# A change to a kernel

A Trainium2 kernel in Tile. Each change is traced through the code before it is run; then its result is given, and at the end why.

## The inputs

From the reference program:

~~~python
D_MODEL = 2048
BATCH = 1
SEQ = 256
DEPTH = 1
EPS = 1e-6
BLOCK = 128
NEG_INF = -1e30
MLA_HEADS = 8
MLA_NOPE = 128
MLA_ROPE = 64
MLA_V = 128
MLA_Q_RANK = 512
MLA_KV_RANK = 256
MLA_QK = MLA_NOPE + MLA_ROPE
ROPE_THETA = 10000.0
SWA_HEADS = 16
SWA_KV_HEADS = 2
SWA_HD = 64
SWA_GROUP = SWA_HEADS // SWA_KV_HEADS
WINDOW = 128
N_BUCKETS = 32
MAX_DISTANCE = 128
PEER_HEADS = 8
PEER_NKEYS = 128
PEER_N = PEER_NKEYS * PEER_NKEYS
PEER_DQ = 256
PEER_TOPK = 16
PEER_CHUNK = 64
MLA_OUT = MLA_HEADS * MLA_V
SWA_OUT = SWA_HEADS * SWA_HD
MIX_WIDTH = MLA_OUT + SWA_OUT
IN_SPLITS = (MLA_Q_RANK, MLA_KV_RANK, MLA_ROPE, SWA_HEADS * SWA_HD, SWA_KV_HEADS * SWA_HD, SWA_KV_HEADS * SWA_HD)
IN_COLS = sum(IN_SPLITS)
GRID_W = 64
DA_HEADS = 4
DA_HEAD_DIM = 128
DA_WIDTH = DA_HEADS * 2 * DA_HEAD_DIM
Q_BLOCK = 128
NA_HEADS = 8
NA_HEAD_DIM = 128
NA_WIDTH = NA_HEADS * NA_HEAD_DIM
NA_KH_MAX = 8
NA_KW = 16
D_FF = 4 * D_MODEL
N_BRANCHES = 2
IN_COLS_2 = sum(IN_SPLITS_2)
def setup_inputs(seed=0):
    out = dict(first_inputs(seed))
    for name, value in second_inputs(seed + 1).items():
        if name != "x":
            out[name + "_2"] = value
    return out
def setup_inputs(seed=0):
    import zlib
    import numpy as np
    out = dict(_drawn_inputs(seed))
    spreads = {}
    factors = {'swa_sinks': 2.759, 'lam_k1_2': 64.0, 'na_rpb_2': 4.796, 'lam_k2_2': 3.724}
    for name, (base, spread) in spreads.items():
        noise = np.random.default_rng([zlib.crc32(name.encode()), seed]).standard_normal(out[name].shape)
        drawn = base * np.exp(spread * noise) if base else spread * noise
        out[name] = __import__('jax').numpy.asarray(drawn.astype(out[name].dtype))
    for name, factor in factors.items():
        out[name] = (out[name] * factor).astype(out[name].dtype)
    return out
~~~

## The kernel

This version passes the check below. Parts that the changes do not touch are left out, as marked.

~~~python
from contextlib import ExitStack
import numpy as np
import concourse.bass as bass
import concourse.tile as tile
from concourse import mybir
F32 = mybir.dt.float32
F32R = mybir.dt.float32r
BF16 = mybir.dt.bfloat16
I32 = mybir.dt.int32
U32 = mybir.dt.uint32
AF = mybir.ActivationFunctionType
ALU = mybir.AluOpType
AX = mybir.AxisListType
PSUM = bass.MemoryType.PSUM
DRAM = bass.MemoryType.DRAM
P = 128
S = 256
D = 2048
EPS = 1e-6
NEG = -1e30
NBLK = 128
N0 = 64
NPARK = 36
TPB = 4
W_IN_COLS = [(1856, 256), (832, 512), (1344, 512), (512, 320), (0, 512)]
# ... lines 26 to 37 stand in the diff
    0x3dcccccd, 0x3d99940e, 0x3d6655c3, 0x3d2cba15, 0x3d0186e2, 0x3cc24350, 0x3c91ad39, 0x3c5a7bf1,
    0x3c23d70a, 0x3bf5b9b0, 0x3bb8449c, 0x3b8a2e77, 0x3b4f3e37, 0x3b1b690d, 0x3ae91528, 0x3aaec98e,
    0x3a83126f, 0x3a44948c, 0x3a136a16, 0x39dd1726, 0x39a5cb5f, 0x3978a814, 0x393a7753, 0x390bd472,
], np.uint32).view(np.float32)
INV_FREQ_2 = np.array([
    0x3f800000, 0x3f5dafd7, 0x3f3ff911, 0x3f263de0, 0x3f0ff59a, 0x3ef953cf, 0x3ed7e89b, 0x3ebaf81b,
    0x3ea1e89b, 0x3e8c3504, 0x3e72d423, 0x3e5247ed, 0x3e361887, 0x3e1db040, 0x3e088d77, 0x3dec7fd6,
# ... lines 45 to 50 left out
], np.uint32).view(np.float32)
PACK = {}
def _pack_columns():
    c = 0
    for name, n in [("g1", 16), ("gqa", 4), ("gkva", 2), ("gout", 16), ("g2", 16), ("gpre", 16), ("gmlp", 16),
# ... lines 56 to 61 left out
class HL:
    def __init__(self, his, los, per):
        self.his, self.los, self.per = his, los, per
    def hi(self, k):
        return self.his[k // self.per][:, k % self.per, :]
    def lo(self, k):
        return self.los[k // self.per][:, k % self.per, :]
    def from_k(self, n):
        return HL(self.his[n // self.per:], self.los[n // self.per:], self.per)
class Net:
# ... lines 72 to 77 left out
    def col(self, name, k=0, n=1):
        c = PACK[name][0] + k
        return self.pack[:, c:c + n]
    def unit(self, src, n):
        nc = self.nc
        raw = self.stream.tile([P, 1024], F32, name="raw")
        nc.sync.dma_start(raw[:, :n], src)
        hi = self.stream.tile([P, 1024], F32R, name="hi")
        nc.scalar.activation(hi[:, :n], raw[:, :n], AF.Copy)
# ... lines 87 to 89 left out
    def bank(self, tag="mm"):
        t = self.psum.tile([P, 512], F32, name=tag, tag=tag, bufs={"mm": 4, "tr": 2, "at": 2}[tag])
        return t
    def linear(self, x, nk, src, widths, evac, base=0, k0=0, ktot=None, lat0=0, fill=None):
        mm = self.nc.tensor.matmul
        ktot = ktot or nk
        off = base
        for c, n in enumerate(widths):
            ps = [self.bank(), self.bank()]
            for j in range(nk // 2):
                o = off + (k0 // 2 + j) * P * 2 * n
                hi, lo = self.unit(src[o:o + P * 2 * n].rearrange("(p f) -> p f", p=P), 2 * n)
                for kk in range(2):
                    k = 2 * j + kk
                    wh, wl = hi[:, kk * n:(kk + 1) * n], lo[:, kk * n:(kk + 1) * n]
                    for t in range(2):
                        o = ps[t][:, :n]
                        sh = x.hi(lat0 + k)[:, t * P:(t + 1) * P]
                        sl = x.lo(lat0 + k)[:, t * P:(t + 1) * P]
                        mm(o, sh, wh, start=(k == 0), stop=False)
                        mm(o, sh, wl, start=False, stop=False)
                        mm(o, sl, wh, start=False, stop=(k == nk - 1))
                if fill is not None:
                    fill(c * (nk // 2) + j)
            off += P * ktot * n
            for t in range(2):
                evac(c, t, ps[t][:, :n])
    def split_t(self, src, ks, x, gain=None, tag="tr"):
        nc = self.nc
        ks = list(ks)
        for i in range(0, len(ks), 2):
            tr = self.bank(tag)
            for j, k in enumerate(ks[i:i + 2]):
                for t in range(2):
                    nc.tensor.transpose(tr[:, j * 256 + t * P:j * 256 + (t + 1) * P], src(t, k), self.ident)
            for j, k in enumerate(ks[i:i + 2]):
                v = tr[:, j * 256:(j + 1) * 256]
                if gain is None:
                    nc.scalar.activation(x.hi(k), v, AF.Copy)
                    nc.vector.tensor_tensor(x.lo(k), v, x.hi(k).bitcast(F32), op=ALU.subtract)
                else:
                    g = gain(k)
                    nc.scalar.activation(x.hi(k), v, AF.Copy, scale=g)
                    nc.vector.scalar_tensor_tensor(x.lo(k), v, g, x.hi(k).bitcast(F32),
# ... lines 134 to 143 stand in the diff
        jv = j[:, :n]
        if len(src.shape) == 3:
            jv = jv.rearrange("p (a b) -> p a b", a=src.shape[1])
        self.nc.scalar.activation(jv, src, AF.Square, accum_out=out)
    def bcast(self, pool, src, n, name):
        t = pool.tile([P, n], F32, name=name)
        self.nc.gpsimd.dma_start(t, bass.AP(tensor=src.tensor, offset=src.offset, ap=[[0, P], [1, n]]))
        return t
    def run(self):
        nc, tc, ctx, a = self.nc, self.tc, self.ctx, self.a
        self.const = ctx.enter_context(tc.tile_pool(name="const", bufs=1, reuse_waits="tile"))
        self.junk = ctx.enter_context(tc.tile_pool(name="junkp", bufs=1, reuse_waits="tile"))
        self.stream = ctx.enter_context(tc.tile_pool(name="stream", bufs=3, reuse_waits="tile"))
        self.psum = ctx.enter_context(tc.tile_pool(name="ps", bufs=1, space=PSUM))
        self.dram = ctx.enter_context(tc.tile_pool(name="dr", bufs=1, space=DRAM))
        const = self.const
        self.pack = const.tile([P, PACK_W], F32, name="pack")
        self.mhalf = const.tile([P, 32], F32, name="mhalf")
        nc.vector.memset(self.mhalf, -0.5)
        ip = const.tile([P, P], F32, name="ip")
        nc.gpsimd.iota(ip, pattern=[[1, P]], base=0, channel_multiplier=-1, allow_small_or_imprecise_dtypes=True)
        self.ident = const.tile([P, P], F32, name="ident")
        nc.vector.tensor_scalar(self.ident, ip, 0.0, None, op0=ALU.is_equal)
        self.iota = const.tile([P, P], F32, name="iota")
        nc.gpsimd.iota(self.iota, pattern=[[1, P]], base=0, channel_multiplier=0,
                       allow_small_or_imprecise_dtypes=True)
        self.hD = self.dram.tile([2, P, D], F32, name="hD")
        self.h2D = self.dram.tile([2, P, D], F32, name="h2D")
        self.xp_stack = ExitStack()
        self.xp = self.xp_stack.enter_context(tc.tile_pool(name="xtp", bufs=1, side="right", reuse_waits="tile"))
        self.block1()
        self.peer_blocks()
        self.block2()
    def load_rows(self, dst, src):
        for hf in range(2):
            for t in range(2):
                self.nc.gpsimd.dma_start(dst[:, t, hf * 1024:(hf + 1) * 1024], src[t][:, hf * 1024:(hf + 1) * 1024])
    def xt_tiles(self, pool, **kw):
        his, los = [], []
        for i in range(2):
            hi = pool.tile([P, 8, S], F32R, name=f"xh{i}", **kw)
            his.append(hi)
            lo = pool.tile([P, 8, S], F32R, name=f"xl{i}", **kw)
            los.append(lo)
        return HL(his, los, 8)
    def rope_tables(self, pool, posf):
        nc = self.nc
        ang = pool.tile([P, 2, 32], F32, name="ang")
        for t in range(2):
            nc.vector.tensor_scalar(ang[:, t], self.col("invf", 0, 32), posf[:, t:t + 1], None, op0=ALU.mult)
        magic = 12582912.0
        k = pool.tile([P, 2, 32], F32, name="rk")
        nc.vector.tensor_scalar(k, ang, float(1.0 / (2.0 * np.pi)), magic, op0=ALU.mult, op1=ALU.add)
        nc.vector.tensor_scalar(k, k, magic, None, op0=ALU.subtract)
        c1 = np.float32(6.28125)
        c2 = np.uint32(np.float32(2.0 * np.pi - float(c1)).view(np.uint32) & np.uint32(0xFFFFF000)).view(np.float32)
        c3 = np.float32(2.0 * np.pi - float(c1) - float(c2))
        r = pool.tile([P, 2, 32], F32, name="rr")
        nc.vector.scalar_tensor_tensor(r, k, -float(c1), ang, op0=ALU.mult, op1=ALU.add)
        nc.vector.scalar_tensor_tensor(r, k, -float(c2), r, op0=ALU.mult, op1=ALU.add)
# ... lines 204 to 208 left out
        nc.scalar.activation(sh, r, AF.Sin, scale=0.5)
# ... lines 210 to 215 left out
    def t5_bias(self, pool, s8, posf, prow):
        nc = self.nc
        w = s8("t5w", [P, 7, P])
        n, acc, posrow, prev = w[:, 0:2], w[:, 2:4], w[:, 4:6].rearrange("p a b -> p (a b)"), w[:, 6]
# ... lines 220 to 229 left out
        nc.vector.tensor_scalar(acc, n, 16.0, None, op0=ALU.min)
# ... lines 231 to 252 left out
        for pc in range(4):
            both = s8("t5oh", [P, 2, 16 * P], BF16)
# ... lines 255 to 263 left out
        def look(g, pc):
            for u in range(2):
# ... lines 266 to 272 left out
                nc.vector.tensor_reduce(bm[c0 // P][:, :, c0 % P:c0 % P + 8],
                                        ps[:, :384].rearrange("p (c r h) -> p h c r", c=8, r=3, h=16),
                                        axis=AX.X, op=ALU.add)
        def mask(b):
# ... lines 277 to 280 left out
            for i, w in enumerate(wide):
                src = bm[1][:, 8 * i:8 * i + 8]
                nc.gpsimd.affine_select(w[:, :, 0:P], src, pattern=[[0, 8], [1, P]],
                                        compare_op=ALU.is_gt, fill=NEG, base=0, channel_multiplier=-1)
                nc.gpsimd.affine_select(w[:, :, P:2 * P], src, pattern=[[0, 8], [-1, P]],
                                        compare_op=ALU.is_ge, fill=NEG, base=0, channel_multiplier=1)
        steps = [(look, g, pc) for g in range(2) for pc in range(4)] + [(mask, 0)]
        steps += [(look, g, pc) for g in range(2, 4) for pc in range(4)] + [(mask, 1)]
        return bm[0], wide, steps
    def rope_apply(self, pool, out, x, t1, t2, heads, half):
# ... lines 291 to 293 left out
        x1, x2 = x[:, :, 0:half], x[:, :, half:2 * half]
        b = lambda ap: ap[:, None, :].to_broadcast([P, heads, half])
        nc.vector.tensor_tensor(out[:, :, 0:half], x1, b(t1[0]), op=ALU.mult)
        nc.vector.tensor_tensor(tmp[:, :, 0:half], x2, b(t2[0]), op=ALU.mult)
        nc.vector.tensor_tensor(out[:, :, half:2 * half], x2, b(t1[1]), op=ALU.mult)
        nc.vector.tensor_tensor(tmp[:, :, half:2 * half], x1, b(t2[1]), op=ALU.mult)
        nc.vector.tensor_tensor(out[:, :, 0:half], out[:, :, 0:half], tmp[:, :, 0:half], op=ALU.subtract)
        nc.vector.tensor_tensor(out[:, :, half:2 * half], out[:, :, half:2 * half], tmp[:, :, half:2 * half],
                                op=ALU.add)
    def block1(self):
# ... lines 304 to 306 left out
        with ExitStack() as c1:
            bp = c1.enter_context(tc.tile_pool(name="b1", bufs=1, reuse_waits="tile"))
            wk = c1.enter_context(tc.tile_pool(name="b1w", bufs=2, reuse_waits="tile"))
            ar = c1.enter_context(tc.tile_pool(name="ar", bufs=1, reuse_waits="tile"))
            def s8(name, shape, dt=F32):
                t = ar.tile(shape, dt, name=name, tag="s8", bufs=SLOTS)
                return t
            def x8(name, shape, tag):
# ... lines 315 to 318 left out
            for t in range(2):
                r = s8(f"xr{t}", [P, D])
                xr.append(r)
# ... lines 322 to 330 left out
            self.split_t(lambda t, k: xr[t][:, k * P:(k + 1) * P], range(16), x, lambda k: self.col("g1", k))
            ss1 = bp.tile([P, 2, 4], F32, name="ss1")
            for t in range(2):
                for c in range(4):
                    self.sumsq(ss1[:, t, c:c + 1], xr[t][:, c * 512:(c + 1) * 512], 512)
            ss1s = bp.tile([P, 2], F32, name="ss1s")
            nc.vector.tensor_reduce(ss1s, ss1, axis=AX.X, op=ALU.add)
            r1 = self.rstd(bp, ss1s, 2, D, "r1")
            qlat = bp.tile([P, 2, 512], F32, name="qlat")
            kvl = bp.tile([P, 2, 320], F32, name="kvl")
            kvs = bp.tile([P, 2, 256], F32, name="kvs")
            qs = s8("qs", [P, 2, 1024])
            def ev_in(c, t, ps):
                dst = [kvs[:, t], qs[:, t, 0:512], qs[:, t, 512:1024], kvl[:, t], qlat[:, t]][c]
                nc.scalar.activation(dst, ps, AF.Copy, scale=r1[:, t:t + 1])
# ... lines 346 to 362 stand in the diff
            self.tri = bp.tile([P, 2 * P], F32, name="tri")
            nc.vector.memset(self.tri, 0.0)
            nc.gpsimd.affine_select(self.tri[:, P:2 * P], self.tri[:, P:2 * P], pattern=[[-1, P]],
# ... lines 366 to 421 stand in the diff
                ss = bp.tile([P, 2, 2], F32, name="ssg" + nm)
                for t in range(2):
                    for c in range(2):
                        self.sumsq(ss[:, t, c:c + 1], o[:, t, c * 512:(c + 1) * 512], 512)
                sg = bp.tile([P, 2], F32, name="sg" + nm)
                nc.vector.tensor_reduce(sg, ss, axis=AX.X, op=ALU.add)
                r = self.rstd(bp, sg, 2, 1024, "rg" + nm)
                for t in range(2):
                    nc.vector.tensor_scalar(o[:, t], o[:, t], r[:, t:t + 1], None, op0=ALU.mult)
                m = HL([s8("mh" + nm, [P, 8, S], F32R)], [s8("ml" + nm, [P, 8, S], F32R)], 8)
                self.split_t(lambda t, k: o[:, t, k * P:(k + 1) * P], range(8), m, lambda k: self.col("gout", k0 + k))
                return m
            def ev_o1(c, t, ps):
                hv = hr[t][:, c * 512:(c + 1) * 512]
                nc.vector.tensor_tensor(hv, ps, hv, op=ALU.add)
            def ev_o2(c, t, ps):
                hv = hr[t][:, c * 512:(c + 1) * 512]
                nc.vector.tensor_tensor(hv, ps, hv, op=ALU.add)
                self.sumsq(self.ss2[:, t, c:c + 1], hv, 512)
                nc.gpsimd.dma_start(self.hD[t][:, c * 512:(c + 1) * 512], hv)
                if t == 1:
                    self.split_t(lambda t, k: hr[t][:, k * P:(k + 1) * P], range(4 * c, 4 * c + 4), self.hx,
                                 lambda k: self.col("g2", k))
            m = group(osw, "s", 8)
            for t in range(2):
# ... lines 447 to 455 stand in the diff
            self.hx = self.xt_tiles(self.xp)
            self.ss2 = self.const.tile([P, 2, 4], F32, name="ss2")
            self.linear(m, 8, a["w_out"], [512] * 4, ev_o2, k0=0, ktot=16)
    def mla_tables(self, bp, posf):
        nc, a = self.nc, self.a
        cos, sin = self.rope_tables(bp, posf)
        gq = self.bcast(bp, a["mla_q_gain"], 192, "gq")
        gk = self.bcast(bp, a["mla_k_gain"], 192, "gk")
        gqk = bp.tile([P, 1], F32, name="gqk")
        nc.vector.tensor_tensor(gqk, self.col("gq_n"), self.col("gk_n"), op=ALU.mult)
        tabs = {}
        for nm, g in (("q", gq), ("k", gk)):
            tt = bp.tile([P, 2, 4, 32], F32, name="rt" + nm)
            for t in range(2):
                g1, g2 = g[:, 128:160], g[:, 160:192]
                nc.gpsimd.tensor_tensor(tt[:, t, 0], g1, cos[:, t], op=ALU.mult)
                nc.gpsimd.tensor_tensor(tt[:, t, 1], g2, cos[:, t], op=ALU.mult)
                nc.gpsimd.tensor_tensor(tt[:, t, 2], g2, sin[:, t], op=ALU.mult)
# ... lines 474 to 489 stand in the diff
        qsT = s8("qsT", [P, 8, S])
# ... lines 491 to 524 stand in the diff
            kn = P * (b + 1)
            hb = 512 // kn
            if "z" not in acc:
                acc["z"] = wk.tile([P, 8], F32, name="z")
            z = acc["z"]
            ps = self.bank("tr")
            for i, hh in enumerate(h0 + j for j in gr):
                hf = slice(64 * (hh % 2), 64 * (hh % 2) + 64)
                nc.tensor.matmul(ps[:, i * kn:(i + 1) * kn], qsT[hf, hh // 2, b * P:(b + 1) * P],
                                 ksT[hf, hh // 8, 0:kn], start=True, stop=True)
            sb = wk.tile([P, 512], F32, name="sb", bufs=SB)
            sv = sb.rearrange("p (a b) -> p a b", a=hb)
            if b == 0:
                bv = bias0[:, h0 + gr.start:h0 + gr.stop:2]
            else:
                bv = bias1[h0 // 8][:, gr.start:gr.stop:2]
            nc.vector.scalar_tensor_tensor(sv, ps.rearrange("p (a b) -> p a b", a=hb), 0.125, bv,
                                           op0=ALU.mult, op1=ALU.add)
            sm = wk.tile([P, 3, 8], F32, name="sm", bufs=3)
            mx, nm, es = sm[:, 0, :hb], sm[:, 1, :hb], sm[:, 2, :hb]
            nc.vector.tensor_reduce(mx, sv, axis=AX.X, op=ALU.max)
            sl = sink[:, h0 + gr.start:h0 + gr.stop:2]
# ... lines 547 to 550 left out
            for i, j in enumerate(gr):
                nc.scalar.activation(sb[:, i * kn:(i + 1) * kn], sb[:, i * kn:(i + 1) * kn], AF.Exp,
                                     bias=nm[:, i:i + 1], accum_out=z[:, j:j + 1])
            zv = z[:, gr.start:gr.stop:2]
            nc.vector.tensor_tensor(zv, zv, es, op=ALU.add)
            return sb
        def turn(it, sb):
            return self.p_transpose(wk, sb, 4)
        def values(it, pT):
            b, h0, gr, acc, last = it
            if "po" not in acc:
                acc["po"] = self.bank("at")
            po, z = acc["po"], acc["z"]
            for i, j in enumerate(gr):
                for kb in range(b + 1):
                    nc.tensor.matmul(po[:, j * 64:(j + 1) * 64],
                                     pT[:, (i * (b + 1) + kb) * P:(i * (b + 1) + kb + 1) * P],
                                     kvs[:, kb, 128 + (h0 // 8) * 64:128 + (h0 // 8) * 64 + 64],
                                     start=(kb == 0), stop=(kb == b))
            if last:
                nc.vector.reciprocal(z, z)
# ... lines 572 to 584 stand in the diff
        knT = x8("knT", [P, 8, S], "xl0")
        peT = x8("peT", [P, 2, 4, S], "xh1")
        qpT, kpT = peT[:, 0], peT[:, 1]
        sq_r, pes = [], []
        for t in range(2):
            pes.append(s8(f"pe{t}", [P, 2, 8, 64]))
        tq, tk = tabs["q"], tabs["k"]
        def kprep(t):
            kt = kv[t]
            kpe = kvl[:, t, None, 256:320]
            ssk = wk.tile([P, 8], F32, name="ssk")
            sq2 = s8("sq2", [P, 8, 128])
            nc.gpsimd.tensor_tensor(sq2, kt[:, :, 0:128], kt[:, :, 0:128], op=ALU.mult)
            nc.vector.tensor_reduce(ssk, sq2, axis=AX.X, op=ALU.add)
            sspe = wk.tile([P, 1], F32, name="sspe")
            self.sumsq(sspe, kvl[:, t, 256:320], 64)
            nc.vector.tensor_scalar(ssk, ssk, sspe[:, 0:1], None, op0=ALU.add)
            rk = self.rstd(wk, ssk, 8, 192, "rkk")
            kpr = wk.tile([P, 1, 64], F32, name="kpr")
            self.rope_apply(wk, kpr, kpe, (tk[:, t, 0], tk[:, t, 1]), (tk[:, t, 2], tk[:, t, 3]), 1, 32)
            nc.gpsimd.tensor_tensor(pes[t][:, 1], kpr.to_broadcast([P, 8, 64]),
                                    rk[:, :, None].to_broadcast([P, 8, 64]), op=ALU.mult)
            nc.gpsimd.tensor_tensor(kt[:, :, 0:128], kt[:, :, 0:128], rk[:, :, None].to_broadcast([P, 8, 128]),
                                    op=ALU.mult)
        def qprep(t):
            qt = q[t]
            ssq = wk.tile([P, 8], F32, name="ssq")
            sq = s8("sq", [P, 8, 192])
            nc.gpsimd.tensor_tensor(sq, qt, qt, op=ALU.mult)
            nc.vector.tensor_reduce(ssq, sq, axis=AX.X, op=ALU.add)
            rq = self.rstd(wk, ssq, 8, 192, "rq")
            sc = bp.tile([P, 8], F32, name=f"scq{t}")
            nc.vector.tensor_scalar(sc, rq, float(192 ** -0.5), None, op0=ALU.mult)
            sq_r.append(sc)
            self.rope_apply(wk, pes[t][:, 0], qt[:, :, 128:192], (tq[:, t, 0], tq[:, t, 1]),
                            (tq[:, t, 2], tq[:, t, 3]), 8, 32)
        def turn_q(t, i):
            tr = self.bank("tr")
            for j in range(4):
                nc.tensor.transpose(tr[:, j * P:(j + 1) * P], q[t][:, i + j, 0:128], self.ident)
            nc.scalar.activation(qnT[:, i:i + 4, t * P:(t + 1) * P], tr.rearrange("p (a b) -> p a b", a=4), AF.Copy,
                                 scale=gqk[:, 0:1])
        def turn_k(t, i):
            tr = self.bank("tr")
            for j in range(4):
                nc.tensor.transpose(tr[:, j * P:(j + 1) * P], kv[t][:, i + j, 0:128], self.ident)
            nc.scalar.activation(knT[:, i:i + 4, t * P:(t + 1) * P], tr.rearrange("p (a b) -> p a b", a=4), AF.Copy)
        def turn_pe(t, w):
            tr = self.bank("tr")
            for j in range(4):
# ... lines 635 to 659 stand in the diff
            kn = P * (b + 1)
            hb = 512 // kn
            sc = sq_r[b]
            if "z" not in acc:
                acc["z"] = wk.tile([P, 8], F32, name="z")
            z = acc["z"]
            ps = self.bank("tr")
            for i, hh in enumerate(gr):
# ... lines 668 to 672 left out
            sb = wk.tile([P, 512], F32, name="sb", bufs=SB)
            sv = sb.rearrange("p (a b) -> p a b", a=hb)
            nc.vector.tensor_tensor(sv, ps.rearrange("p (a b) -> p a b", a=hb),
                                    self.tri[:, None, 2 * P - kn:2 * P].to_broadcast([P, hb, kn]), op=ALU.add)
            sm = wk.tile([P, 3, 8], F32, name="sm", bufs=3)
            mx, nm = sm[:, 0, :hb], sm[:, 1, :hb]
            nc.vector.tensor_reduce(mx, sv, axis=AX.X, op=ALU.max)
            nc.vector.scalar_tensor_tensor(nm, mx, -1.0, sc[:, gr.start:gr.stop:2], op0=ALU.mult, op1=ALU.mult)
            for i, j in enumerate(gr):
                nc.scalar.activation(sb[:, i * kn:(i + 1) * kn], sb[:, i * kn:(i + 1) * kn], AF.Exp,
                                     bias=nm[:, i:i + 1], scale=sc[:, j:j + 1], accum_out=z[:, j:j + 1])
            return sb
        def turn(it, sb):
            return self.p_transpose(wk, sb, 4)
        def values(it, pT):
            b, gr, acc, last = it
            if "po" not in acc:
                acc["po"] = [self.bank("at"), self.bank("at")]
            po, z = acc["po"], acc["z"]
            for i, j in enumerate(gr):
                for kb in range(b + 1):
                    nc.tensor.matmul(po[j // 4][:, (j % 4) * P:(j % 4 + 1) * P],
                                     pT[:, (i * (b + 1) + kb) * P:(i * (b + 1) + kb + 1) * P],
                                     kv[kb][:, j, 128:256], start=(kb == 0), stop=(kb == b))
            if last:
                nc.vector.reciprocal(z, z)
                for i in range(2):
                    nc.vector.tensor_tensor(
                        oml[:, b, i * 512:(i + 1) * 512].rearrange("p (h d) -> p h d", d=128),
                        po[i].rearrange("p (h d) -> p h d", d=128),
                        z[:, 4 * i:4 * i + 4, None].to_broadcast([P, 4, 128]), op=ALU.mult)
        for b in range(2):
# ... lines 705 to 711 stand in the diff
        for i in range(n):
            nc.tensor.transpose(tr[:, i * P:(i + 1) * P], sb[:, i * P:(i + 1) * P], self.ident)
        pT = pool.tile([P, 512], F32, name="pT", tag=tag, bufs=6 if tag == "w5" else 2)
        nc.vector.tensor_copy(pT[:, :n * P], tr[:, :n * P])
        return pT
    def stat_block(self, x, src, out, nunit=2, fill=None):
        mm = self.nc.tensor.matmul
        nk = 8 * nunit
        for u in range(nunit):
            hi, lo = self.unit(src[u], 1024)
            for kk in range(8):
                k = 8 * u + kk
                wh, wl = hi[:, kk * P:(kk + 1) * P], lo[:, kk * P:(kk + 1) * P]
                mm(out, wh, x.hi(k), start=(k == 0), stop=False)
                mm(out, wh, x.lo(k), start=False, stop=False)
                mm(out, wl, x.hi(k), start=False, stop=(k == nk - 1))
                if fill is not None and k % 4 == 3:
                    fill(k // 4)
# ... lines 730 to 738 left out
    def peer_blocks(self):
        nc, tc, a = self.nc, self.tc, self.a
        with ExitStack() as c1:
# ... lines 742 to 748 left out
            with tc.tile_pool(name="rt", bufs=1, reuse_waits="tile") as rt:
# ... lines 750 to 758 left out
            with tc.tile_pool(name="gw", bufs=4, reuse_waits="tile") as gw:
                done = 0
                def onehots():
                    res = []
                    for tk in range(done, done + TPB):
# ... lines 764 to 768 left out
                        res.append((o2, o1))
# ... lines 770 to 782 left out
                for blk in range(NPARK, NBLK):
                    ps = self.bank()
                    if done < S:
                        gps = self.bank("at")
                        oh = onehots()
                        def fill(i):
                            nc.tensor.matmul(gps[:, i * P:(i + 1) * P], oh[i][0], oh[i][1], start=True, stop=True)
# ... lines 790 to 801 left out
            with tc.tile_pool(name="vb", bufs=2, reuse_waits="tile") as vb:
# ... lines 803 to 805 left out
    def rows_block(self, src, wh, wl, y, first, last):
        mm = self.nc.tensor.matmul
        units = []
        def half(hf, ts):
# ... lines 810 to 832 left out
        nc.vector.tensor_tensor(wl, src, wh.bitcast(F32), op=ALU.subtract)
# ... lines 834 to 840 left out
    def renorm(self, rt, r2, x):
        nc = self.nc
        tr = self.bank("tr")
# ... lines 844 to 856 left out
    def route(self, rt, x, i1T, i2T, gT):
        nc, a = self.nc, self.a
        s2 = rt.tile([P, 2], F32, name="s2")
        nc.vector.tensor_reduce(s2, self.ss2, axis=AX.X, op=ALU.add)
# ... lines 861 to 865 left out
        for cb in range(16):
# ... lines 867 to 883 left out
            if cb % 2 == 1:
                hd = cb // 2
# ... lines 886 to 899 left out
        gs = rt.tile([P, 2, 8, 16], F32, name="gsm")
# ... lines 901 to 905 left out
        nc.vector.tensor_reduce(zs, gsv, axis=AX.X, op=ALU.add)
# ... lines 907 to 909 left out
        for t in range(2):
            for w in range(2):
                for hh in range(0, 8, 2):
# ... lines 913 to 916 left out
                    src = sif[:, t].rearrange("p (h w) k -> p h w k", w=2)[:, hh:hh + 2, w]
# ... lines 918 to 920 left out
        tr = self.bank("tr")
# ... lines 922 to 932 left out
    def block2(self):
        nc, tc, a = self.nc, self.tc, self.a
        sm = self.ctx.enter_context(self.tc.tile_pool(name="b2s", bufs=1, reuse_waits="tile"))
        with ExitStack() as c1:
# ... lines 937 to 945 left out
            mp = c1.enter_context(tc.tile_pool(name="b2m", bufs=1, reuse_waits="tile"))
            mixed = mp.tile([P, 2, D], F32, name="mixed")
# ... lines 948 to 976 left out
        nc.vector.tensor_reduce(sy, ssy, axis=AX.X, op=ALU.add)
# ... lines 978 to 992 left out
        nc.vector.tensor_reduce(sz, ssz, axis=AX.X, op=ALU.add)
# ... lines 994 to 1032 left out
    def mix_in(self, c2, sm, sg, oax, onx):
# ... lines 1034 to 1051 left out
        nc.vector.tensor_reduce(sx, ssx, axis=AX.X, op=ALU.add)
        rx = self.rstd(sm, sx, 2, D, "rx")
        hp.close()
        bp = c2.enter_context(tc.tile_pool(name="b2", bufs=1, reuse_waits="tile"))
        wk = c2.enter_context(tc.tile_pool(name="b2w", bufs=2, reuse_waits="tile"))
# ... lines 1057 to 1061 left out
        ps = self.bank("at")
# ... lines 1063 to 1078 left out
        dst = [qaT, qaT, kaT, kaT, va, va, qnT, qnT, knT, knT, vn, vn]
        def ev(c, t, ps):
# ... lines 1081 to 1092 left out
            src = raw
            if c < 4:
                src = wk.tile([P, 4, P], F32, name="ro", tag="w5", bufs=6)
# ... lines 1096 to 1103 left out
            tr = self.bank("tr")
# ... lines 1105 to 1118 left out
        for hd in range(4):
# ... lines 1120 to 1150 left out
        on = {}
        for h0 in range(0, 8, 2):
# ... lines 1153 to 1176 left out
                o = wk.tile([P, 256], F32, name="on", tag="oo", bufs=3)
# ... lines 1178 to 1192 left out
def _na_bias(rpb):
    gw, kw, rows, khm = 64, 16, 4, 8
    col = np.arange(gw)
# ... lines 1196 to 1205 left out
def layout(i):
# ... lines 1207 to 1216 left out
    kp = lambda v: v.reshape(-1, P).T
# ... lines 1218 to 1267 left out
~~~

## The check

Each version is built for the chip and then run in the instruction-level simulator with its race detector on. The run must end, and the outputs must be finite and agree with the reference within bounds. A version can fail by a data race, a semaphore race, a deadlock, NaN or inf, wrong values, a read of memory that it has not written, or a refusal by the build. The simulator fills memory that was never written with NaN and refuses most reads of bytes that still belong to an earlier tile. Tile gives a tile its slot at its first write; tiles of one tag take their slots in the order in which the code first writes them, while other ready work may be reordered; a deadlock over slots is found when the kernel is built.

## Change 1, to the kernel above

~~~diff
--- before.py
+++ after.py
@@ -26,12 +26,15 @@
 W_IN_CHUNKS = [n for _, n in W_IN_COLS]
 SLOTS = 12
 T5_FROM = 10
-GAP1 = 2
-GAP2 = 0
+T5_STEP = 0.67
+PREP_A, TURN_A, PREP_B, TURN_B = 17, 20, 25, 28
+SWA_G = (22, 1.5, 31, 1.5)
+LAGS = (2, 3)
+KV_SPLIT, Q_SPLIT = 36, 41
+KPREP, KTURN = (44, 45), (47, 48)
+QPREP, QTURN = (50, 51), (52, 56)
+MLA_G = (54, 1, 58, 1)
 SB = 5
-LAG = 1
-KV_AT = 12
-Q_AT = 2
 T5_STEPS = [19, 21, 24, 27, 31, 35, 40, 46, 52, 59, 67, 77, 87, 99, 113]
 INV_FREQ_1 = np.array([
     0x3f800000, 0x3f3ff911, 0x3f0ff59a, 0x3ed7e89b, 0x3ea1e89b, 0x3e72d424, 0x3e361887, 0x3e088d77,
@@ -134,10 +137,14 @@
                                                    op0=ALU.mult, op1=ALU.subtract)
     def rstd(self, pool, ss, n, width, name):
         nc = self.nc
-        m = pool.tile([P, n], F32, name=name + "_m")
+        dims = list(n) if isinstance(n, tuple) else [n]
+        m = pool.tile([P] + dims, F32, name=name + "_m")
         nc.vector.tensor_scalar(m, ss, 1.0 / width, EPS, op0=ALU.mult, op1=ALU.add)
-        r = pool.tile([P, n], F32, name=name)
-        nc.gpsimd.tensor_tensor(r, m, self.mhalf[:, :n], op=ALU.pow)
+        r = pool.tile([P] + dims, F32, name=name)
+        half = self.mhalf[:, :int(np.prod(dims))]
+        if len(dims) == 2:
+            half = half.rearrange("p (a b) -> p a b", a=dims[0])
+        nc.gpsimd.tensor_tensor(r, m, half, op=ALU.pow)
         return r
     def sumsq(self, out, src, n):
         j = self.junk.tile([P, 512], BF16, name="junk")
@@ -346,17 +353,9 @@
             posf = bp.tile([P, 2], F32, name="posf")
             nc.vector.tensor_copy(posf, posi)
             bias0, bias1, steps = self.t5_bias(bp, s8, posf, prow)
-            def drive(gen, start=0, pace=lambda u: 1):
-                def fill(u):
-                    if u >= start:
-                        for _ in range(pace(u)):
-                            next(gen, None)
-                return fill
-            def t5_steps():
-                for f, *args in steps:
-                    f(*args)
-                    yield
-            t5 = t5_steps()
+            self.units, self.plan = 0, []
+            for i, (f, *args) in enumerate(steps):
+                self.at(T5_FROM + i * T5_STEP, f, *args)
             sink = self.bcast(bp, a["swa_sinks"], 16, "sink")
             gs = bp.tile([P, 1], F32, name="gs")
             nc.vector.tensor_tensor(gs, self.col("gsq"), self.col("gsk"), op=ALU.mult)
@@ -366,56 +365,57 @@
                                     compare_op=ALU.is_ge, fill=NEG, base=0, channel_multiplier=1)
             tabs, gqk = self.mla_tables(bp, posf)
             hr = []
-            self.linear(x, 16, a["w_in"], W_IN_CHUNKS[:3], ev_in, fill=drive(t5, T5_FROM, lambda u: 1 + u % 2))
+            swa = self.swa(bp, wk, s8, qs, kvs, gs, sink, bias0, bias1)
             def mixed():
-                yield from t5
+                for i in range(18):
+                    next(t5)
+                    if i >= T5_TWO and i % 2 == 0:
+                        continue
+                    if i == 17:
+                        next(swa)
+                        self.swa_prep[0]()
+                    yield
+                self.swa_prep[1]()
+                yield
                 yield from swa
-            swa = self.swa(bp, wk, s8, qs, kvs, gs, sink, bias0, bias1)
             mid = mixed()
+            def fill_in(u):
+                if u >= T5_FROM:
+                    next(mid, None)
+                if u == PREP_A:
+                    self.swa_prep[0]()
+            self.swa(bp, wk, s8, qs, kvs, gs, sink, bias0, bias1)
             ssa = bp.tile([P, 4], F32, name="ssa")
-            lat = HL([s8("lh", [P, 6, S], F32R)], [s8("ll", [P, 6, S], F32R)], 6)
-            def with_split(at, pace, *args):
-                def fill(u):
-                    for _ in range(pace(u)):
-                        next(mid, None)
-                    if u == at:
-                        self.split_t(*args, tag="at")
-                return fill
-            self.linear(x, 16, a["w_in"], W_IN_CHUNKS[3:], lambda c, t, ps: ev_in(c + 3, t, ps),
-                        base=D * sum(W_IN_CHUNKS[:3]),
-                        fill=with_split(KV_AT, lambda u: 1, lambda t, k: kvl[:, t, (k - 4) * P:(k - 3) * P], range(4, 6),
-                                        lat, lambda k: self.col("gkva", k - 4)))
-            for t in range(2):
-                self.sumsq(ssa[:, 2 + t:3 + t], kvl[:, t, 0:256], 256)
-            rkva = self.rstd(bp, ssa[:, 2:4], 2, 256, "rkva")
-            for t in range(2):
-                self.sumsq(ssa[:, t:t + 1], qlat[:, t], 512)
-            rqa = self.rstd(bp, ssa[:, 0:2], 2, 512, "rqa")
-            q = [s8(f"q{t}", [P, 8, 192]) for t in range(2)]
-            kv = [s8(f"kv{t}", [P, 8, 256]) for t in range(2)]
+            lat, q, kv, rk, osw_m = [], [], [], [], []
+            def kv_split():
+                lat.append(HL([s8("lh", [P, 6, S], F32R)], [s8("ll", [P, 6, S], F32R)], 6))
+                self.split_t(lambda t, k: kvl[:, t, (k - 4) * P:(k - 3) * P], range(4, 6), lat[0],
+                             lambda k: self.col("gkva", k - 4), tag="mm")
+                for t in range(2):
+                    self.sumsq(ssa[:, 2 + t:3 + t], kvl[:, t, 0:256], 256)
+                rk.append(self.rstd(bp, ssa[:, 2:4], 2, 256, "rkva"))
+            def q_split():
+                self.split_t(lambda t, k: qlat[:, t, k * P:(k + 1) * P], range(4), lat[0],
+                             lambda k: self.col("gqa", k), tag="mm")
+                for t in range(2):
+                    self.sumsq(ssa[:, t:t + 1], qlat[:, t], 512)
+                rk.append(self.rstd(bp, ssa[:, 0:2], 2, 512, "rqa"))
+            self.at(KV_SPLIT, kv_split)
+            self.at(Q_SPLIT, q_split)
+            self.linear(x, 16, a["w_in"], W_IN_CHUNKS, ev_in, fill=self.tick)
+            for t in range(2):
+                kv.append(s8(f"kv{t}", [P, 8, 256]))
+            for t in range(2):
+                q.append(s8(f"q{t}", [P, 8, 192]))
             def ev_q(c, t, ps):
                 nc.scalar.activation(q[t].rearrange("p h d -> p (h d)")[:, c * 512:(c + 1) * 512], ps, AF.Copy,
-                                     scale=rqa[:, t:t + 1])
+                                     scale=rk[1][:, t:t + 1])
             def ev_kv(c, t, ps):
                 nc.scalar.activation(kv[t].rearrange("p h d -> p (h d)")[:, c * 512:(c + 1) * 512], ps, AF.Copy,
-                                     scale=rkva[:, t:t + 1])
-            self.linear(lat, 2, a["w_kv_b"], [512] * 4, ev_kv, lat0=4,
-                        fill=with_split(Q_AT, lambda u: 1, lambda t, k: qlat[:, t, k * P:(k + 1) * P], range(4), lat,
-                                        lambda k: self.col("gqa", k)))
-            mla = self.mla(bp, wk, s8, x8, q, kv, kvl, tabs, gqk)
-            def kpart():
-                for r in mla:
-                    if r == "q":
-                        return
-                    yield
-            def both():
-                yield from mid
-                yield from kp
-            kp = kpart()
-            rest = both()
-            self.linear(lat, 4, a["w_q_b"], [512] * 3, ev_q, fill=drive(rest))
-            for _ in rest:
-                pass
+                                     scale=rk[0][:, t:t + 1])
+            self.linear(lat[0], 2, a["w_kv_b"], [512] * 4, ev_kv, lat0=4, fill=self.tick)
+            self.mla(bp, wk, s8, x8, q, kv, kvl, tabs, gqk)
+            self.linear(lat[0], 4, a["w_q_b"], [512] * 3, ev_q, fill=self.tick)
             osw = self.osw
             self.dump("osw", osw)
             def group(o, nm, k0):
@@ -447,9 +447,8 @@
                 r = s8(f"hr{t}", [P, D])
                 hr.append(r)
                 nc.gpsimd.dma_start(r, xrows[t])
-            self.linear(m, 8, a["w_out"], [512] * 4, ev_o1, k0=8, ktot=16, fill=drive(mla))
-            for _ in mla:
-                pass
+            self.linear(m, 8, a["w_out"], [512] * 4, ev_o1, k0=8, ktot=16, fill=self.tick)
+            self.flush(1000)
             oml = self.oml
             self.dump("oml", oml)
             m = group(oml, "m", 0)
@@ -474,16 +473,23 @@
                 nc.gpsimd.tensor_tensor(tt[:, t, 3], g1, sin[:, t], op=ALU.mult)
             tabs[nm] = tt
         return tabs, gqk
-    @staticmethod
-    def staged(items, stages):
-        n = len(stages)
-        state = [None] * len(items)
-        for i in range(len(items) + n - 1):
-            for j in range(n):
-                if 0 <= i - j < len(items):
-                    if stages[j]:
-                        state[i - j] = stages[j](items[i - j], state[i - j])
-            yield
+    def at(self, unit, step, *args):
+        self.plan.append((unit, len(self.plan), step, args))
+    def flush(self, unit):
+        due = sorted(p for p in self.plan if p[0] < unit)
+        self.plan = [p for p in self.plan if p[0] >= unit]
+        for _, _, step, args in due:
+            step(*args)
+    def tick(self, _):
+        self.units += 1
+        self.flush(self.units)
+    def staged(self, items, start, step, stages):
+        state = {}
+        def run(i, f):
+            state[i] = f(items[i], state.get(i))
+        for i in range(len(items)):
+            for lag, f in stages:
+                self.at(start + i * step + lag, run, i, f)
     def swa(self, bp, wk, s8, qs, kvs, gs, sink, bias0, bias1):
         nc = self.nc
         hd = lambda ap: ap.rearrange("p (h d) -> p h d", d=64)
@@ -491,34 +497,51 @@
         ksT = bp.tile([P, 2, S], F32, name="ksT")
         sss = bp.tile([P, 2, 18], F32, name="sss")
         kd = bp.tile([P, 2, 2, 2, 64], F32, name="kd")
-        for t in range(2):
-            for src, n, o in ((kvs[:, t, 0:128], 2, 16), (qs[:, t, 0:512], 8, 0), (qs[:, t, 512:1024], 8, 8)):
-                sq = wk.tile([P, 512], F32, name="sb", bufs=SB)
-                nc.scalar.activation(sq[:, :64 * n], src, AF.Square)
-                nc.vector.tensor_reduce(sss[:, t, o:o + n], hd(sq[:, :64 * n]), axis=AX.X, op=ALU.add)
-            rs = self.rstd(wk, sss[:, t], 18, 64, "rs")
-            nc.vector.tensor_tensor(hd(qs[:, t]), hd(qs[:, t]), rs[:, 0:16, None].to_broadcast([P, 16, 64]),
-                                    op=ALU.mult)
-            for kvh in range(2):
-                nc.vector.tensor_scalar(kd[:, t, kvh],
-                                        kvs[:, t, None, kvh * 64:(kvh + 1) * 64].to_broadcast([P, 2, 64]),
-                                        rs[:, 16 + kvh:17 + kvh], None, op0=ALU.mult)
-        yield
-        yield
-        for t in range(2):
-            for i in range(0, 8, 4):
+        def squares(src, n, dst):
+            sq = wk.tile([P, 512], F32, name="sb", bufs=SB)
+            nc.scalar.activation(sq[:, :64 * n], src, AF.Square)
+            nc.vector.tensor_reduce(dst, hd(sq[:, :64 * n]), axis=AX.X, op=ALU.add)
+        def scale_q(half, rs):
+            for t in range(2):
+                qv = hd(qs[:, t, half * 512:(half + 1) * 512])
+                nc.vector.tensor_tensor(qv, qv, rs[:, t, 0:8, None].to_broadcast([P, 8, 64]), op=ALU.mult)
+        def turn_q(half):
+            for t in range(2):
                 tr = self.bank("tr")
                 for j in range(4):
-                    nc.tensor.transpose(tr[:, j * P:(j + 1) * P], qs[:, t, (i + j) * P:(i + j + 1) * P], self.ident)
-                nc.scalar.activation(qsT[:, i:i + 4, t * P:(t + 1) * P],
+                    o = half * 512 + j * P
+                    nc.tensor.transpose(tr[:, j * P:(j + 1) * P], qs[:, t, o:o + P], self.ident)
+                nc.scalar.activation(qsT[:, 4 * half:4 * half + 4, t * P:(t + 1) * P],
                                      tr.rearrange("p (a b) -> p a b", a=4), AF.Copy, scale=gs[:, 0:1])
+        def prep_a():
+            for t in range(2):
+                squares(kvs[:, t, 0:128], 2, sss[:, t, 8:10])
+                squares(qs[:, t, 0:512], 8, sss[:, t, 0:8])
+            ra = self.rstd(wk, sss[:, :, 0:10], (2, 10), 64, "rsa")
+            scale_q(0, ra)
+            for t in range(2):
+                for kvh in range(2):
+                    nc.vector.tensor_scalar(kd[:, t, kvh],
+                                            kvs[:, t, None, kvh * 64:(kvh + 1) * 64].to_broadcast([P, 2, 64]),
+                                            ra[:, t, 8 + kvh:9 + kvh], None, op0=ALU.mult)
+        def turn_a():
+            turn_q(0)
             tr = self.bank("tr")
-            for kvh in range(2):
-                nc.tensor.transpose(tr[:, kvh * P:(kvh + 1) * P], kd[:, t, kvh].rearrange("p a b -> p (a b)"),
-                                    self.ident)
-            nc.scalar.activation(ksT[:, :, t * P:(t + 1) * P], tr[:, :256].rearrange("p (a b) -> p a b", a=2),
-                                 AF.Copy)
-            yield
+            for t in range(2):
+                for kvh in range(2):
+                    nc.tensor.transpose(tr[:, (2 * kvh + t) * P:(2 * kvh + t + 1) * P],
+                                        kd[:, t, kvh].rearrange("p a b -> p (a b)"), self.ident)
+            nc.scalar.activation(ksT.rearrange("p a b -> p (a b)"), tr, AF.Copy)
+        def prep_b():
+            for t in range(2):
+                squares(qs[:, t, 512:1024], 8, sss[:, t, 10:18])
+            scale_q(1, self.rstd(wk, sss[:, :, 10:18], (2, 8), 64, "rsb"))
+        def turn_b():
+            turn_q(1)
+        self.at(PREP_A, prep_a)
+        self.at(TURN_A, turn_a)
+        self.at(PREP_B, prep_b)
+        self.at(TURN_B, turn_b)
         self.osw = osw = s8("osw", [P, 2, 1024])
         def scores(it, _):
             b, h0, gr, acc, _last = it
@@ -572,13 +595,14 @@
                 nc.vector.tensor_tensor(hd(osw[:, b, h0 * 64:(h0 + 8) * 64]), hd(po),
                                         z[:, :, None].to_broadcast([P, 8, 64]), op=ALU.mult)
         items = []
-        for b in range(2):
-            hb = 512 // (P * (b + 1))
-            for h0 in range(0, 16, 8):
+        for h0 in range(0, 16, 8):
+            for b in range(2):
+                hb = 512 // (P * (b + 1))
                 acc = {}
                 groups = [range(g + par, g + 2 * hb, 2) for g in range(0, 8, 2 * hb) for par in range(2)]
                 items += [(b, h0, gr, acc, gr is groups[-1]) for gr in groups]
-        yield from self.staged(items, [scores] + [None] * LAG + [turn, values])
+        self.staged(items[:6], SWA_G[0], SWA_G[1], [(0, scores), (LAGS[0], turn), (LAGS[1], values)])
+        self.staged(items[6:], SWA_G[2], SWA_G[3], [(0, scores), (LAGS[0], turn), (LAGS[1], values)])
     def mla(self, bp, wk, s8, x8, q, kv, kvl, tabs, gqk):
         nc = self.nc
         qnT = x8("qnT", [P, 8, S], "xh0")
@@ -635,25 +659,19 @@
                 nc.tensor.transpose(tr[:, j * P:(j + 1) * P],
                                     pes[t][:, w, 2 * j:2 * j + 2].rearrange("p a b -> p (a b)"), self.ident)
             nc.scalar.activation(peT[:, w, :, t * P:(t + 1) * P], tr.rearrange("p (a b) -> p a b", a=4), AF.Copy)
-        for t in range(2):
-            kprep(t)
-            yield
-        yield
-        for t in range(2):
+        def turns_k(t):
             turn_k(t, 0)
             turn_k(t, 4)
             turn_pe(t, 1)
-            yield
-        yield "q"
-        for t in range(2):
-            qprep(t)
+        def turns_q(t):
             turn_q(t, 0)
             turn_q(t, 4)
-            yield
-        turn_pe(0, 0)
-        yield
-        turn_pe(1, 0)
-        yield
+            turn_pe(t, 0)
+        for t in range(2):
+            self.at(KPREP[t], kprep, t)
+            self.at(KTURN[t], turns_k, t)
+            self.at(QPREP[t], qprep, t)
+            self.at(QTURN[t], turns_q, t)
         self.oml = oml = s8("oml", [P, 2, 1024])
         def scores(it, _):
             b, gr, acc, _last = it
@@ -705,7 +723,8 @@
             hb = 512 // (P * (b + 1))
             acc = {}
             groups = [range(g + par, g + 2 * hb, 2) for g in range(0, 8, 2 * hb) for par in range(2)]
-            yield from self.staged([(b, gr, acc, gr is groups[-1]) for gr in groups], [scores] + [None] * LAG + [turn, values])
+            self.staged([(b, gr, acc, gr is groups[-1]) for gr in groups], MLA_G[2 * b], MLA_G[2 * b + 1],
+                        [(0, scores), (LAGS[0], turn), (LAGS[1], values)])
     def p_transpose(self, pool, sb, n, tag="pT"):
         nc = self.nc
         tr = self.bank("tr")
~~~

### Trace

1. The diff, in order.
 - Constants: `T5_STEP`, `PREP_A…`, `SWA_G`, `LAGS`, `KV_SPLIT` and the rest replace `GAP1`, `LAG`, `KV_AT`. `SB = 5` stays.
 - `rstd`: `n` may be a tuple; `m` and `r` become `[P, a, b]`, and `mhalf` is viewed the same way.
 - block1, T5 part: `drive` and `t5_steps` go; the steps are put in `self.plan` by `self.at`.
 - block1, input projection: one `linear` over five chunks with `fill=self.tick`; `self.swa(...)` is written twice; `mixed` and `fill_in` are defined.
 - block1, latents: `kv_split` and `q_split` become planned steps using `mm` banks and s8 tiles `lh`, `ll`; `kv` and `q` follow.
 - w_out: `fill=self.tick`, then `self.flush(1000)`.
 - `at`, `flush`, `tick`, `staged`: a sorted plan replaces generators.
 - `swa`: prep and turn split into halves a and b; items ordered by `h0` first.
 - `mla`: the same conversion.

2. `rstd`. For `(2, 10)`, `half = self.mhalf[:, :20]`, and `mhalf` is `[P, 32]`, so 20 fits; the rearrange gives `[P, 2, 10]`, matching `m`. For `(2, 8)` it takes 16. The pow stays on GpSimd with SBUF operands; no PSUM operand appears. This closes.

3. Are the names in `mixed` a build error? It reads `t5`, `T5_TWO` and `self.swa_prep`, none of which is given a value in the new lines. It is a generator function: `mid = mixed()` runs none of its body. Only `fill_in` advances `mid`, and `fill_in` is passed nowhere, since the `linear` call has `fill=self.tick`. The names are never looked up.

4. The two calls of `swa`. The old `swa` was a generator, so a call had no effect until advanced. The new one has no `yield`; its body runs at the call. `swa = self.swa(...)` runs it once, and the bare `self.swa(...)` after `fill_in` runs it again. Each call makes its own `qsT`, `ksT`, `sss`, `kd`, `osw` and registers its own four prep/turn steps and twelve groups. Call them copy 1 and copy 2.

5. Plan order. `flush` sorts by `(unit, index)`. Copy 1 registers first, so the trace order is:
 - 17: prep_a1, prep_a2.
 - 20: turn_a1, turn_a2.
 - 22: scores1(0), scores2(0).
 - 23.5: scores1(1), scores2(1).
 - 24: turn of item 0, both copies.
 - 25: prep_b1, prep_b2, then scores(2), and so on.
 `tick` raises `self.units` and runs what lies below it, so entries at 17 run when units is 18. `linear` over `w_in` makes 5 × 8 = 40 ticks. `qs[:, :, 0:512]` is evacuated after unit 16 and the upper half after unit 24, so prep_a and prep_b each find their rows written.

6. Would two runs give wrong numbers? prep_a2 squares rows that prep_a1 already normalised, so `ra2` for the q part is near 1; `kd` is rebuilt from unscaled `kvs`. The values would stay nearly the same. That is not the fault; the slots are the next question.

7. Slots of `sss`. `sss = bp.tile([P, 2, 18], F32, name="sss")`, and `bp` has `bufs=1`. Both copies share one tag and one slot, so sss2 gets its slot only after the last access of sss1.
 - sss1 accesses: prep_a1 (columns 0:10) and prep_b1, `squares(qs[:, t, 512:1024], 8, sss[:, t, 10:18])` and `sss[:, :, 10:18]` into `rstd`.
 - sss2's first write: the first `tensor_reduce` of prep_a2, at 17.
 prep_b1 is traced at 25, after that write. So the first write of sss2 waits for work that the code writes later. Can the scheduler pull prep_b1 forward, since ready work may be reordered?

8. prep_b1's own needs. Its `squares` writes `sq = wk.tile([P, 512], F32, name="sb", bufs=SB)`. Tag `sb` is also used by `scores`, and tiles of one tag are first written in code order. Before prep_b1's first `sb` come: four of prep_a1, four of prep_a2, then those of scores1(0), scores2(0), scores1(1), scores2(1). So prep_b1's first `sb` write cannot precede the first write of scores1(0)'s `sb`, however many of the five slots are free.

9. scores1(0)'s `sb` is first written by the `scalar_tensor_tensor` that reads `ps`, filled by `nc.tensor.matmul(ps[...], qsT[...], ksT[...])`, which reads qsT1. turn_a1 writes qsT1 from transposes of `qs[:, t, o:o + P]` with half 0. In trace order the last writer of those `qs` columns before turn_a1 is prep_a2's `scale_q(0, ra)`, an in-place multiply by `ra2`. `ra2` is `self.rstd(wk, sss[:, :, 0:10], …)` of copy 2, so it needs sss2.

10. The ring: sss2's first write → release of sss1 → prep_b1 → its `sb`, behind scores1(0)'s `sb` → qsT1 → turn_a1 → scale_q of prep_a2 → ra2 → sss2. Every link is a data dependence, the one-slot rule or same-tag order. Reordering other ready work cannot break it.

11. Correction to a narrower suspicion: `kd` and `ksT` also have one slot each. kd2's write needs turn_a1 finished, and turn_a1 needs scale_q2, which the code writes before kd2; that chain alone has no ring. The `sss` ring does not depend on it.

12. Remaining places. KV_SPLIT 36 has run by the fortieth tick, so `lat[0]` and `rk[0]` exist before the w_kv_b `linear`. Q_SPLIT 41 runs inside its four ticks, so `rk[1]` exists before w_q_b. Each half has six items (two for b = 0, four for b = 1); the last `values` falls at 31 + 7.5 + 3 = 41.5, before `group(osw, …)`. `self.osw` is copy 2's tile, which would be written in full. No second fault is needed here.

13. Forecast. Near-equal values from the doubled work would not matter, because the program cannot be scheduled. The stray second call of `swa` makes a slot cycle on `sss`, certain on every schedule, and a slot deadlock is found at the build.

Verdict before the run: it deadlocks (chance of passing: 4 in 100).

### Result

The version deadlocked.

~~~text
DeadlockException: Deadlock detected!
Tile sss_337 (needed by I-902, InstTensorReduce from kernel.py::503) is waiting for a slot of tag 'sss' (without tag= or offset=, a tile's tag is its name) of pool 'b1' (bufs=1); all of that tag's slots are held by sss_332.
Tile hi_2327 (needed by I-2328, InstActivation from kernel.py::89) is waiting for a slot of tag 'hi' (without tag= or offset=, a tile's tag is its name) of pool 'stream' (bufs=3); all of that tag's slots are held by hi_2201, hi_2245, hi_2305.
Tile raw_2437 (needed by I-2438, InstDMACopy from kernel.py::87) is waiting for a slot of tag 'raw' (without tag= or offset=, a tile's tag is its name) of pool 'stream' (bufs=3); all of that tag's slots are held by raw_2325, raw_2353, raw_2393.
If the tiles on a line above must be live at the same time, raise bufs= for their tag or give some of them another tag.
  line 1283, in kernel: with tile.TileContext(nc, schedule_with_timeline_sim=True) as tc:
~~~

## Trying a fix

Steps 4, 7 and 10 found this. In the message, sss_337, needed by I-902, is the second call's `sss`, and sss_332 the first's, holding the only b1 slot. The hi_2327 and raw_2437 lines are stream tiles stalled behind that ring. The bare `self.swa(...)` must go.

~~~diff
--- before.py
+++ after.py
@@ -385,5 +385,4 @@
                 if u == PREP_A:
                     self.swa_prep[0]()
-            self.swa(bp, wk, s8, qs, kvs, gs, sink, bias0, bias1)
             ssa = bp.tile([P, 4], F32, name="ssa")
             lat, q, kv, rk, osw_m = [], [], [], [], []
~~~

One call leaves one `sss`, so the ring has no second tile to wait for. At most two `z` tiles overlap, and `sb` stays within five. The plan is empty when `mla` registers, so no sort key repeats. By count the MLA phase may fill all 12 s8 slots but not exceed them. The main risk is the left-out T5 lines, whose tiles share that tag; `mixed` and `fill_in` stay unused. Chance of passing: 88 in 100.

The patched version passed the check.

The run confirms that one call of `swa` is enough for the check; the patched version was not run on a chip. The patch cures the fault and gives up nothing of the planned overlap. The forecast's count of 12 s8 slots rests partly on left-out T5 lines, so it was a guess that the pass does not prove. `mixed`, `fill_in` and `osw_m` remain unused and could also go.

## Why change 1 failed

Tile's rules decide the case: a tag in a pool with `bufs=1`, whose tiles give no `bufs=` of their own, has one slot, held until the last use of its tile, and tiles of one tag are first written in code order. The second `sss` therefore waits for a step of the first copy that itself waits, through `sb`, `qsT` and `qs`, for the second. Before the change `swa` was a generator, called once and inert until `yield from swa`.

On a chip. The build stops while the instructions are being ordered, so no program exists and nothing reaches a chip.

The trace in hindsight. The trace's forecast was right, and steps 7 to 10 decided it.

Step 5 is false in "25: prep_b1, prep_b2, then scores(2)". `flush` sorts equal units by plan index, and the first copy registers all its entries before the second. At 25 the first copy's `prep_b`, `values` of item 0 and `scores` of item 2 therefore precede the second copy's `prep_b`. The ring does not use that order.

Step 11 names `ksT` but tests the chain of `kd` alone. `ksT` likely closes a ring too. The second copy's `turn_a` waits for the first copy's later scores, whose `ps` tiles, of tag `tr`, come behind the `ps` of the second copy's first scores, and the matmuls that write that one read the second `ksT`. No run tested this ring alone; the patched version has one `ksT`.

To carry over. When a generator becomes a function that plans its steps at the call, count its remaining calls, and for each tag with fewer slots than the copies together need, check whether a first write of the second copy must wait for the last use of a tile of the first copy, in a step that itself waits for that write.
